# A change to a kernel

A Trainium2 kernel in Tile for eight cores. Each change is traced through the code before it is run; then its result is given, and at the end why.

## The inputs

From the reference program:

~~~python
D_MODEL = 1024
BATCH = 1
SEQ = 512
DEPTH = 1
A_HEADS = 8
A_HEAD_DIM = 64
A_WIDTH = A_HEADS * A_HEAD_DIM
MOBA_BLOCK = 256
MOBA_TOPK = 3
MOBA_QCHUNK = 32
ROPE_THETA = 10000.0
B_HEADS = 4
B_HEAD_DIM = 128
B_WIDTH = B_HEADS * B_HEAD_DIM
MLSTM_CHUNK = 64
CONV_WIDTH = 4
D_FF = ((8 * D_MODEL + 3 * 256 - 1) // (3 * 256)) * 256
NORM_EPS = 1e-6
IN_SIZES = [A_WIDTH, A_WIDTH, A_WIDTH,
            2 * B_WIDTH,
            B_WIDTH, B_WIDTH,
            B_HEADS, B_HEADS,
            D_MODEL, D_MODEL]
IN_WIDTH = sum(IN_SIZES)
IN_SPLITS = [int(s) for s in np.cumsum(IN_SIZES)[:-1]]
kernel_name = "moba_mlstm_gated_hybrid"
_drawn_inputs = setup_float32
def setup_float32(seed: int = 0) -> dict:
    key = jax.random.key(0)
    ks = jax.random.split(key, 16)
    nrm = jax.random.normal
    f32 = jnp.float32
    return {
        "x": nrm(ks[0], (BATCH, SEQ, D_MODEL), f32),
        "norm_mix_g": 1.0 + 0.02 * nrm(ks[1], (DEPTH, D_MODEL), f32),
        "w_in": nrm(ks[2], (DEPTH, D_MODEL, IN_WIDTH), f32) * D_MODEL ** -0.5,
        "conv_w": nrm(ks[3], (DEPTH, CONV_WIDTH, 2 * B_WIDTH), f32) * CONV_WIDTH ** -0.5,
        "b_igate": 0.1 * nrm(ks[4], (DEPTH, B_HEADS), f32),
        "b_fgate": jnp.linspace(3.0, 6.0, B_HEADS, dtype=f32)[None, :] + 0.1 * nrm(ks[5], (DEPTH, B_HEADS), f32),
        "mlstm_norm_g": 1.0 + 0.02 * nrm(ks[6], (DEPTH, B_WIDTH), f32),
        "w_proj_a": nrm(ks[7], (DEPTH, A_WIDTH, D_MODEL), f32) * A_WIDTH ** -0.5,
        "w_proj_b": nrm(ks[8], (DEPTH, B_WIDTH, D_MODEL), f32) * B_WIDTH ** -0.5,
        "w_out": nrm(ks[9], (DEPTH, D_MODEL, D_MODEL), f32) * D_MODEL ** -0.5,
        "norm_ffn_g": 1.0 + 0.02 * nrm(ks[10], (DEPTH, D_MODEL), f32),
        "w_gate_up": nrm(ks[11], (DEPTH, D_MODEL, 2 * D_FF), f32) * D_MODEL ** -0.5,
        "w_down": nrm(ks[12], (DEPTH, D_FF, D_MODEL), f32) * D_FF ** -0.5,
        "norm_final_g": 1.0 + 0.02 * nrm(ks[13], (D_MODEL,), f32),
    }
def setup_float32(seed=0):
    import zlib
    import numpy as np
    out = dict(_drawn_inputs(seed))
    spreads = {}
    factors = {'norm_mix_g': 4.548,
     'b_igate': 64.0,
     'mlstm_norm_g': 21.373,
     'norm_ffn_g': 4.1,
     'norm_final_g': 7.515}
    for name, (base, spread) in spreads.items():
        noise = np.random.default_rng([zlib.crc32(name.encode()), seed]).standard_normal(out[name].shape)
        drawn = base * np.exp(spread * noise) if base else spread * noise
        out[name] = __import__('jax').numpy.asarray(drawn.astype(out[name].dtype))
    for name, factor in factors.items():
        out[name] = (out[name] * factor).astype(out[name].dtype)
    return out
def setup_inputs():
    return {k: jnp.asarray(v).astype(jnp.bfloat16) for k, v in setup_float32(0).items()}
~~~

## The kernel

This version passes the check below. Parts that the changes do not touch are left out, as marked.

~~~python
import ml_dtypes
import numpy as np
import concourse.bass as bass
from concourse import mybir
from concourse.libnrt import PhysicalAddress, get_dma_mask_from_physical, logical_to_physical_core_id
F32 = mybir.dt.float32
BF = mybir.dt.bfloat16
ACT = mybir.ActivationFunctionType
ALU = mybir.AluOpType
AX = mybir.AxisListType
EPS = 1e-6
GROUPS = [list(range(8))]
def input_shard_spec():
    r8 = ("core_a", "core_b", "hbm")
    r4 = ("core_a", "core_b")
    return {
        "b_igate": (None, r4),
        "b_fgate": (None, r4),
        "mlstm_norm_g": (None, r8),
        "w_down": (None, r8, None),
    }
def _tables():
    r = np.arange(128)
    half = 32
    inv = 10000.0 ** (-np.arange(half, dtype=np.float64) / half)
    ang = np.arange(512, dtype=np.float64)[None, :] * inv[r % 32][:, None]
    cos = np.cos(ang)
    sin = np.sin(ang) * np.where((r % 64) < 32, 1.0, -1.0)[:, None]
    swap = np.zeros((128, 128))
    swap[(r // 64) * 64 + (r + 32) % 64, r] = 1.0
    bf = np.concatenate([swap, cos, sin], axis=1)
    both16 = (r[:, None] % 16 == r[None, :] % 16).astype(np.float32)
    return bf.astype(ml_dtypes.bfloat16), both16
def kernel(tc, ins, outs):
    nc = tc.nc
    V, S, G, PE = nc.vector, nc.scalar, nc.gpsimd, nc.tensor
# ... lines 37 to 39 left out
    ENG = mybir.EngineType
    with tc.sbuf_pool(name="sb", bufs=1) as sb, tc.sbuf_pool(name="tmp", bufs=3) as tmp, \
            tc.psum_pool(name="ps", bufs=1) as pp, \
            tc.tile_pool(name="dram", bufs=1, space=bass.MemoryType.DRAM) as dr, \
            tc.manual_schedule(engines={ENG.PE, ENG.DVE, ENG.Activation, ENG.Pool, ENG.SP}):
        def tf(name, shape=(128, 512)):
            return tmp.tile(list(shape), F32, name=name, tag="f")
        def tl(name, shape, dt=BF):
            return sb.tile(shape, dt, name=name)
        def ps(bank, shape=(128, 512), dt=F32):
            return pp.tile(list(shape), dt, name=f"b{bank}", tag=f"b{bank}")
        Ya = tl("Ya", [64, 8, 64])
# ... lines 52 to 55 left out
        Uf = [tl(f"Uf{c}", [128, 2, 8, 64]) for c in range(1, 4)]
        U0 = [tl(f"U0{h}", [128, 8, 64]) for h in range(2)]
        R1 = tl("R1", [128, 4], F32)
# ... lines 59 to 64 left out
        gmr = tl("gmr", [8, 128])
        def ld(dst, src):
            nc.sync.dma_start(out=dst, in_=src)
        ld(gmr[:], ins["norm_mix_g"][0].rearrange("(k p) -> k p", p=128))
        def ldx(q, eng):
            eng.dma_start(out=x_sb[:, :, q * 256:(q + 1) * 256], in_=xv[:, :, q * 256:(q + 1) * 256])
        for q in range(3):
# ... lines 72 to 76 left out
        W = ins["w_in"][0].rearrange("(k p) c -> p k c", p=128)
# ... lines 78 to 89 left out
        xo = tl("xo", [128, 512])
        def ldxo(h):
            ld(xo[h * 64:(h + 1) * 64, :],
               ins["x"][0].rearrange("(j r) c -> j r c", j=4)[:, bass.ds(pid * 16, 16), h * 512:(h + 1) * 512])
# ... lines 94 to 101 left out
        wa = tl("wa", [128, 4, 1024])
        wb = tl("wb", [128, 4, 1024])
        wo = tl("wo", [128, 8, 1024])
# ... lines 105 to 112 left out
        gl16 = tl("gl16", [128, 128])
        gll = tl("gll", [128, 2, 64])
# ... lines 115 to 117 left out
        WG = ins["w_gate_up"][0].rearrange("(k p) c -> p k c", p=128)
        def hold(*aps):
            for a in aps:
                G.memset(a, 0.0)
        def load_mid():
            hold(wa[0:1, 2:4, 0:1], wo[0:1, 0:5, 0:1])
            ld(wa[:, 2:4], Wa[:, 2:4])
            for k in range(0, 4, 2):
                ld(wo[:, k:k + 2], Wo[:, k:k + 2])
            ld(wo[:, 4], Wo[:, 4])
        def load_wo(k):
            hold(wo[0:1, k:k + 1, 0:1])
            ld(wo[:, k], Wo[:, k])
        def load_late(c):
            hold(wg[0:1, c::4, 0:1], wu[0:1, c::4, 0:1])
            for w, o in ((wg, 0), (wu, 2816)):
                ld(w[:, c::4], WG[:, c::4, bass.ds(pid * 352 + o, 352)])
        def load_down():
            G.memset(wd[0:1, :, 0:1], 0.0)
            ld(wd[:, 0:2], ins["w_down"][0][0:256].rearrange("(k p) c -> p k c", p=128))
            ld(wd[0:96, 2], ins["w_down"][0][256:352])
        idb = tl("idb", [128, 128])
        G.memset(idb[:], 1.0)
        G.affine_select(out=idb[:], in_=idb[:], pattern=[[-1, 128]], compare_op=ALU.is_equal,
                        fill=0.0, base=0, channel_multiplier=1)
        ident = idb[:]
# ... lines 144 to 160 left out
        G.dma_start(out=gfr[:], in_=ins["norm_ffn_g"][0].rearrange("(k p) -> k p", p=128))
# ... lines 162 to 164 left out
        mhalf = tl("mhalf", [128, 4], F32)
# ... lines 166 to 170 left out
        G.affine_select(out=trif[:], in_=trif[:], pattern=[[1, 128]], compare_op=ALU.is_ge,
                        fill=0.0, base=0, channel_multiplier=-1)
        mask = tl("mask", [128, 128])
        G.memset(mask[:], 0.0)
        G.affine_select(out=mask[:], in_=mask[:], pattern=[[-1, 128]], compare_op=ALU.is_ge,
                        fill=-1e30, base=0, channel_multiplier=1)
# ... lines 177 to 185 left out
        G.dma_start(out=cf16[:], in_=cf_d[:])
# ... lines 187 to 190 left out
        ) as cc:
# ... lines 192 to 194 left out
            s_u = list(s_u) + [cc.sems[21]]
            def bcast(dst, src, sem, acq, **kw):
                n = cc.remote_dma_broadcast_einops(dst, src, remote_sem=sem, **kw)
                cc.wait_inc(sem, n, acquire=[acq])
            def a2a_rows(dst, src, sem):
                bcast(dst[:], src[:], sem, dst[:], rearrange="R (S p) j f -> S (j p) R f", sizes=dict(S=8, p=16))
            def warm(bank, n):
                wm = ps(bank)
                for _ in range(n):
                    PE.matmul(wm[:], ident, wrm[:], start=True, stop=True)
# ... lines 205 to 237 left out
            G.tensor_scalar(rs8[:], rs[:], 0.125, None, op0=ALU.mult)
            def proj(w, z, ks=range(8)):
                for k in ks:
                    PE.matmul(z[:], w[:, k], uT[:, k], start=(k == 0), stop=(k == 7))
                return z
# ... lines 243 to 245 left out
            PE.transpose(tp[:, 0:4], cwr[:], idb[0:4, 0:4])
            PE.transpose(tp[:, 8:16], gfr[:], idb[0:8, 0:8])
            cw = tl("cw", [128, 4])
            V.tensor_copy(cw[:], tp[:, 0:4])
            gf = tl("gf", [128, 8], F32)
            V.tensor_copy(gf[:], tp[:, 8:16])
            dg = tl("dg", [128, 4, 128])
            G.tensor_tensor(dg[:], ident.unsqueeze(1).to_broadcast([128, 4, 128]),
                            cw[:].unsqueeze(2).to_broadcast([128, 4, 128]), ALU.mult)
            zif = tl("zif", [128, 4, 2], F32)
            zip_ = ps(2, (128, 4, 8))
            for j in range(4):
                for k in range(8):
                    PE.matmul(zip_[:, j], uT[:, k, j * 128:(j + 1) * 128], wif[:, k], start=(k == 0), stop=(k == 7))
            zqk = ps(1)
            proj(wqk, zqk, range(4))
            rbp = ps(3)
            for j in range(4):
                PE.transpose(rbp[:, j * 128:(j + 1) * 128], rs[:, j:j + 1].to_broadcast([128, 128]), identf[:])
            proj(wqk, zqk, range(4, 8))
            V.tensor_tensor(zif[:],
                            zip_[:].rearrange("p j (a h) -> p j a h", a=2)[:, :, :, bass.ds(vhd, 1)]
                            .rearrange("p j a h -> p j (a h)"),
                            rs[:].unsqueeze(2).to_broadcast([128, 4, 2]), ALU.mult)
            xf = tl("xf", [128, 4], F32)
            V.tensor_scalar(xf[:], zif[:, :, 1], bif[:, 1:2], None, op0=ALU.add)
            nab = tl("nab", [128, 4], F32)
            V.scalar_tensor_tensor(nab[:], xf[:], -1.0, xf[:], op0=ALU.mult, op1=ALU.min)
            ef = tl("ef", [128, 4], F32)
            S.activation(ef[:], nab[:], ACT.Exp)
            rb = tl("rb", [128, 512], F32)
            l1 = tl("l1", [128, 4], F32)
            S.activation(l1[:], ef[:], ACT.Ln, bias=1.0)
            S.copy(rb[:], rbp[:])
            S.preload_act_table_set("exp_and_others")
            lf = tl("lf", [128, 4], F32)
            V.scalar_tensor_tensor(lf[:], xf[:], 0.0, l1[:], op0=ALU.min, op1=ALU.subtract)
            inc = tl("inc", [128, 4], F32)
            V.tensor_tensor_scan(inc[:], onesf[:, 0:4], lf[:], 0.0, op0=ALU.mult, op1=ALU.add)
            V.tensor_tensor(zp[:, 3:515], zq1[:], rb[:], ALU.mult)
            g1s = [ps(4, (128, 2, 256)), ps(5, (128, 2, 256))]
            og = tl("og", [128, 4, 64], F32)
            def g1(j):
                for k in range(8):
                    PE.matmul(g1s[j // 2][:, j % 2, 0:192], uT[:, k, j * 128:(j + 1) * 128], w1[:, k],
                              start=(k == 0), stop=(k == 7))
            def vevac(b, i):
                for j in (2 * b, 2 * b + 1) if i == 0 else ():
                    S.activation(vab[:, j, :, 0:64], g1s[b][:, j % 2, 0:128].rearrange("p (a d) -> p a d", a=2),
                                 ACT.Copy, scale=rs[:, j:j + 1])
                for j in (2 * b, 2 * b + 1) if i else ():
                    S.activation(og[:, j], g1s[b][:, j % 2, 128:192], ACT.Tanh, scale=rs05[:, j:j + 1])
            Fp = ps(7)
            PE.matmul(Fp[:, 0:4], trif[:], lf[:], start=True, stop=False)
            PE.matmul(Fp[:, 1:4], onesf[:], inc[:, 0:3], start=False, stop=True)
            g1(0)
            Fs = tl("Fs", [128, 4], F32)
            V.tensor_copy(Fs[:], Fp[:, 0:4])
            aa = tl("aa", [128, 4], F32)
            V.scalar_tensor_tensor(aa[:], zif[:, :, 0], bif[:, 0:1], Fs[:], op0=ALU.add, op1=ALU.subtract)
            abp = ps(2)
            for j in range(4):
                PE.transpose(abp[:, j * 128:(j + 1) * 128], aa[:, j:j + 1].to_broadcast([128, 128]), identf[:])
            cv = ps(6)
            for t in range(4):
                PE.matmul(cv[:], dg[:, t], zp[:, t:t + 512], start=(t == 0), stop=(t == 3))
            ra = tl("ra", [128, 512])
            rbb = tl("rbb", [128, 512])
            V.tensor_tensor(ra[:], zqk[:], cosT, ALU.mult)
            V.tensor_tensor(rbb[:], zqk[:], sinT, ALU.mult)
            rps = [ps(3, (128, 256)), ps(7, (128, 256))]
            for t in range(2):
                PE.matmul(rps[t][:], ident, ra[:, t * 256:(t + 1) * 256], start=True, stop=False)
                PE.matmul(rps[t][:], swap, rbb[:, t * 256:(t + 1) * 256], start=False, stop=True)
            Mb = tl("Mb", [128, 512], F32)
            V.tensor_tensor_scan(Mb[:], zer[:], abp[:], 0.0, op0=ALU.max, op1=ALU.max)
            qT = tl("qT", [64, 512])
            kT = tl("kT", [64, 512])
            th = tf("th")
            S.activation(th[:], cv[:], ACT.Tanh, scale=0.5)
            for t in range(2):
                a, b = slice(t * 256, (t + 1) * 256), slice(256 - t * 256, 512 - t * 256)
                S.copy(qT[:, b], rps[1 - t][0:64])
                V.tensor_tensor(kT[:, a], rps[t][64:128], rb[64:128, a], ALU.mult)
            V.scalar_tensor_tensor(Qk[:, 0], th[:], 1.0, cv[:], op0=ALU.add, op1=ALU.mult)
            g1(1)
            Md = [tl(f"Md{j}", [128, 512 - 128 * j], F32) for j in range(4)]
            Wm = [tl(f"Wm{j}", [128, 512 - 128 * j], F32) for j in range(4)]
            dia = tl("dia", [128, 4, 128], F32)
            for j in range(4):
                n = 512 - 128 * j
                G.affine_select(out=Md[j][:], in_=Mb[:, 128 * j:], pattern=[[1, n]],
                                compare_op=ALU.is_ge, fill=1e30, base=0, channel_multiplier=-1)
                S.activation(Wm[j][:], Md[j][:], ACT.Exp, scale=-1.0, bias=aa[:, j:j + 1])
            for arm in tc.SwitchCoreId([ENG.Pool]):
                peer = logical_to_physical_core_id(arm.logical ^ 1, arm.node_id_4) % 128
# ... lines 342 to 348 left out
            for w in (64, 32, 16):
                G.tensor_tensor(dia[:, :, 0:w], dia[:, :, 0:w], dia[:, :, w:2 * w], ALU.add)
            fm = tl("fm", [128, 4], F32)
            nmx = tl("nmx", [128, 4], F32)
            sps = [ps(1), ps(0), ps(7), ps(2)]
            Ps = [tl(f"P{j}", [128, 128 * (j + 1)]) for j in range(4)]
            for j in range(4):
                n = (j + 1) * 128
                PE.matmul(sps[j][:, 0:n], qT[:, j * 128:n], kT[:, 0:n], start=True, stop=False)
                PE.matmul(sps[j][:, j * 128:n], ident, mask[:], start=False, stop=True)
                V.reduce_max(nmx[:, j:j + 1], sps[j][:, 0:n], axis=AX.X, negate=True)
                if j % 2:
                    V.tensor_tensor(nmx[:, j - 1:j + 1], nmx[:, j - 1:j + 1], rs8[:, j - 1:j + 1], ALU.mult)
                    if j == 3:
                        vevac(0, 0)
                    for i in (j - 1, j):
                        S.activation(Ps[i][:], sps[i][:, 0:(i + 1) * 128], ACT.Exp, scale=rs8[:, i:i + 1],
                                     bias=nmx[:, i:i + 1])
            g1(2)
# ... lines 368 to 371 left out
            for j in range(4):
                PE.matmul(mps[j], Qk[:, bass.ds(1 - par, 1), j * 128:(j + 1) * 128].rearrange("c o n -> c (o n)"),
                          Qk[:, bass.ds(par, 1), 128 * j:].rearrange("c o n -> c (o n)"), start=True, stop=True)
            g1(3)
            for j in (0, 1, 3, 2):
                p = tl(f"Pm{j}", [128, 512 - 128 * j])
                V.scalar_tensor_tensor(p[:], mps[j], csc, Wm[j][:], op0=ALU.mult, op1=ALU.mult)
                Pm.append(p)
                if j == 1:
                    V.tensor_reduce(fm[:], dia[:, :, 0:16], axis=AX.X, op=ALU.add)
                    G.tensor_tensor(fm[:], fm[:], Fs[:], ALU.add)
                    G.tensor_scalar(fm[:], fm[:], -85.0, None, op0=ALU.max)
            Pm = [Pm[0], Pm[1], Pm[3], Pm[2]]
            vevac(1, 0)
            flo = tl("flo", [128, 4], F32)
            S.activation(flo[:], fm[:], ACT.Exp, scale=-1.0)
            vevac(0, 1)
            vevac(1, 1)
            PT = tl("PT", [128, 4, 512])
            pt01 = ps(0, (128, 4, 128), BF)
            pts = [pt01[:, 0:1], pt01[:, 1:3], ps(7, (128, 4, 128), BF)[:, 0:3], ps(2, (128, 4, 128), BF)[:]]
            for j in range(4):
                for s in range(j + 1):
                    PE.transpose(pts[j][:, s], Ps[j][:, s * 128:(s + 1) * 128], ident)
            for j in range(4):
                (V.tensor_copy if j < 3 else S.copy)(PT[:, 0:j + 1, j * 128:(j + 1) * 128], pts[j])
            np_ = ps(3, (128, 4, 128))
            for j in range(4):
                for s in range(j + 1):
                    PE.matmul(np_[:, j, 0:65], Pm[s][:, (j - s) * 128:(j - s + 1) * 128], vab[:, s, 1],
                              start=(s == 0), stop=(s == j))
            wgs = [wgg[:, :, 0:128], wgg[:, :, 128:256]]
            zga = ps(6)
            proj(wgs[0], zga)
            yp = ps(1, (128, 4, 128))
            for j in range(4):
                for s in range(j + 1):
                    PE.matmul(yp[:, j, 0:65], PT[:, s, j * 128:(j + 1) * 128], vab[:, s, 0],
                              start=(s == 0), stop=(s == j))
            zgb = proj(wgs[1], ps(7))
            gts = [tl(f"gt{i}", [128, 8, 64]) for i in range(2)]
            def gate(i, z):
                zg = tf(f"zg{i}")
                V.tensor_tensor(zg[:], z[:], rb[:], ALU.mult)
                S.activation(gts[i][:].rearrange("c s (j p) -> c j s p", j=4),
                             zg[:].rearrange("c (j s p) -> c j s p", j=4, s=8), ACT.Tanh, scale=0.5)
                bcast(Gt[:, :, i], gts[i][:], s_g[i], Gt[:, :, i], rearrange="R c S f -> S c R f")
            den = tl("den", [128, 4, 1], F32)
            V.tensor_tensor(den[:], np_[:, :, 64:65], flo[:].unsqueeze(2), ALU.max)
            V.scalar_tensor_tensor(den[:], np_[:, :, 64:65], -1.0, den[:], op0=ALU.mult, op1=ALU.max)
            rd = tl("rd", [128, 4, 1], F32)
            V.reciprocal(rd[:], den[:])
            V.scalar_tensor_tensor(og[:], og[:], 1.0, gml[:].unsqueeze(1).to_broadcast([128, 4, 64]),
                                   op0=ALU.add, op1=ALU.mult)
            hb = tl("hb", [128, 4, 64], F32)
            V.tensor_tensor(hb[:], np_[:, :, 0:64], rd[:].to_broadcast([128, 4, 64]), ALU.mult)
            hsq = tl("hsq", [128, 4, 64], F32)
            S.activation(hsq[:], hb[:], ACT.Square, scale=2.0 * 128 ** -0.5)
            yb = tl("yb", [128, 4, 64])
            V.tensor_tensor(yb[:], hb[:], og[:], ALU.mult)
            a2a_rows(Yb, yb, s_yb)
            hss = tl("hss", [128, 4, 1], F32)
            V.reduce_sum(hss[:].rearrange("p j o -> p (j o)"), hsq[:], axis=AX.X)
            a2a_rows(Ys, hss, s_ys)
            ry = tl("ry", [128, 4, 1], F32)
            V.reciprocal(ry[:], yp[:, :, 64:65])
            ya = tl("ya", [128, 4, 64])
            V.tensor_tensor(ya[:], yp[:, :, 0:64], ry[:].to_broadcast([128, 4, 64]), ALU.mult)
            a2a_rows(Ya, ya, s_ya)
            load_wo(5)
            load_wo(6)
            sqb = tl("sqb", [64, 4], F32)
            V.tensor_tensor(sqb[:], Ys[:, 0::2, 0], Ys[:, 1::2, 0], ALU.add)
            rsb_ = tl("rsb", [64, 4], F32)
            V.tensor_scalar(sqb[:], sqb[:], 4 * EPS, None, op0=ALU.add)
            G.tensor_tensor(rsb_[:], sqb[:], mhalf[0:64], ALU.pow)
            gate(0, zga)
            dgb = tl("dgb", [64, 4, 64])
            def tr64(bank, src, rhs, eng, name):
                t = ps(bank, (128, 4, 64))
                for f in range(4):
                    PE.matmul(t[:, f], src(f), rhs(f), start=True, stop=True)
                d = tl(name, [128, 4, 64])
                eng(d[:], t[:])
                return d
            def mz(w, yT, z, hf):
                for c in range(4):
                    cc_ = 4 * hf + c
                    for k in range(4):
                        PE.matmul(z[:, c], w[:, k, cc_ * 128:(cc_ + 1) * 128], yT[:, k],
                                  start=(k == 0), stop=(k == 3))
                return z
            hps = [ps(4, (128, 256)), ps(5, (128, 256))]
            for b in range(2):
                PE.matmul(hps[b][:], ident, xo[:, b * 256:(b + 1) * 256], start=True, stop=False)
            yaT = tr64(2, lambda f: Ya[:, 2 * f:2 * f + 2].rearrange("t r d -> t (r d)"),
                       lambda f: idb[0:64, 0:64], S.copy, "yaT")
            gate(1, zgb)
            V.tensor_tensor(dgb[:], idb[0:64, 0:64].unsqueeze(1).to_broadcast([64, 4, 64]),
                            rsb_[:].unsqueeze(2).to_broadcast([64, 4, 64]), ALU.mult)
            load_wo(7)
            load_late(0)
            load_late(1)
            S.preload_act_table_set("silu_and_others")
            za2 = [mz(wa, yaT, ps(0, (128, 4, 64)), 0)]
            ybT = tr64(6, lambda f: Yb[:, 2 * f:2 * f + 2].rearrange("t e d -> t (e d)"),
                       lambda f: dgb[:, f], V.tensor_copy, "ybT")
            za2.append(mz(wa, yaT, ps(1, (128, 4, 64)), 1))
            zb2 = [mz(wb, ybT, ps((7, 3)[hf], (128, 4, 64)), hf) for hf in range(2)]
            ma = tl("ma", [128, 8, 64])
            mb = tl("mb", [128, 8, 64])
            def mstt(dst, hf, r0, z):
                V.scalar_tensor_tensor(dst[:, 4 * hf:4 * hf + 4],
                                       Gt[:, r0 + 2 * hf:r0 + 2 * hf + 2].rearrange("c r i t -> c (r i) t"), 1.0,
                                       z[hf][:], op0=ALU.add, op1=ALU.mult)
            def madd(hf):
                V.tensor_tensor(ma[:, 4 * hf:4 * hf + 4], ma[:, 4 * hf:4 * hf + 4],
                                mb[:, 4 * hf:4 * hf + 4], ALU.add)
            mstt(mb, 0, 0, za2)
            mstt(ma, 0, 4, zb2)
            madd(0)
            mstt(mb, 1, 0, za2)
            mstt(ma, 1, 4, zb2)
            madd(1)
            warm(2, 2)
            for kh in range(2):
                for b in range(2):
                    for k in range(4 * kh, 4 * kh + 4):
                        for h in range(2):
                            PE.matmul(hps[b][h * 64:(h + 1) * 64], ma[:, k],
                                      wo[:, k, h * 512 + b * 256:h * 512 + (b + 1) * 256],
                                      start=False, stop=(k == 7))
            h1b = tl("h1b", [128, 512])
            sq1 = tl("sq1", [128, 2], F32)
            us = [tl(f"us{c}", [128, 2, 64]) for c in range(4)]
            for b in range(2):
                (V.tensor_copy, S.copy)[b](h1b[:, b * 256:(b + 1) * 256], hps[b][:])
            for b in range(2):
                S.activation(junk[:, 0:256], hps[b][:], ACT.Square, accum_out=sq1[:, b:b + 1])
                up = ps((6, 0)[b], (128, 2, 2, 64))
                for i in range(2):
                    c = 2 * b + i
                    PE.matmul(up[:, i].rearrange("p h t -> p (h t)"), h1b[:, c * 128:(c + 1) * 128], ident,
                              start=True, stop=True)
                for i in range(2):
                    c = 2 * b + i
                    hs = [(h, h + 1) for h in range(2)] if c == 0 else [(0, 2)]
                    for h0, h1_ in hs:
                        n = h1_ - h0
                        V.tensor_tensor(us[c][:, h0:h1_].rearrange("f h (p j) -> f h j p", j=4),
                                        up[:, i, h0:h1_].rearrange("f h (j p) -> f h j p", j=4),
                                        gf[:, c + 4 * h0:c + 4 * h1_ - 3:4].unsqueeze(2).unsqueeze(3)
                                        .to_broadcast([128, n, 4, 16]), ALU.mult)
                        if c == 0:
                            bcast(U0[h0][:], us[0][:, h0], s_u[4 * h0], U0[h0][:], repeat="R c f -> S c R f")
                            if h0:
                                load_late(2)
                    if c:
                        bcast(Uf[c - 1][:], us[c][:], s_u[c], Uf[c - 1][:], repeat="R c h f -> S c h R f")
            load_late(3)
            h1 = tl("h1", [128, 512], F32)
            for b in range(2):
                S.copy(h1[:, b * 256:(b + 1) * 256], hps[b][:])
            r1 = tl("r1", [64, 1], F32)
            m1 = tl("m1", [64, 1], F32)
            h1r = tl("h1r", [128, 4, 128], F32)
            h1d = dr.tile([64, 1024], F32, name="h1d")
            ss2 = tl("ss2", [128, 1], F32)
            ss3 = tl("ss3", [64, 1], F32)
            V.tensor_tensor(ss2[:], sq1[:, 0:1], sq1[:, 1:2], ALU.add)
            V.tensor_copy(ss3[:], ss2[64:128])
            V.tensor_tensor(m1[:], ss2[0:64], ss3[:], ALU.add)
            V.tensor_scalar(m1[:], m1[:], 1.0 / 1024, EPS, op0=ALU.mult, op1=ALU.add)
            G.tensor_tensor(r1[:], m1[:], mhalf[0:64, 0:1], ALU.pow)
            bcast(R1[:].unsqueeze(2), r1[:], s_r1, R1[:], repeat="R (j p) f -> S (R p) j f", sizes=dict(j=4))
            load_down()
            for h in range(2):
                ld(h1d[:, h * 512:(h + 1) * 512], h1[h * 64:(h + 1) * 64])
            gfin = ins["norm_final_g"]
            ld(gl16[:], gfin.rearrange("(q o n) -> q o n", q=8, o=1).to_broadcast([8, 16, 128]))
            for j in range(3):
                ld(h1r[:, j], h1d[j * 16:(j + 1) * 16].rearrange("p (q n) -> q p n", q=8))
            for h in range(2):
                ld(h1r[:, 3, h * 64:(h + 1) * 64],
                   h1d[48:64, h * 512:(h + 1) * 512].rearrange("p (q f) -> q p f", q=8))
                ld(gll[:, h], gfin.rearrange("(h q o f) -> h q o f", h=2, q=8, o=1)[h].to_broadcast([8, 16, 64]))
            warm(2, 4)
            zs = {}
            def gate_up(j, c):
                for h in range(2):
                    u = U0[h][:] if c == 0 else Uf[c - 1][:, h]
                    for i, w in ((0, wg), (1, wu)):
                        PE.matmul(zs[j][i][:], u.rearrange("f r (p j) -> f j (r p)", j=4)[:, j], w[:, c + 4 * h],
                                  start=(c == 0 and h == 0), stop=(c == 3 and h == 1))
            def glu(j):
                sg = tf(f"sg{j}", (128, 352))
                S.activation(sg[:], zs[j][0][:], ACT.Silu, scale=R1[:, j:j + 1])
                V.scalar_tensor_tensor(hts[j][:, 0:352], zs[j][1][:], R1[:, j:j + 1], sg[:],
                                       op0=ALU.mult, op1=ALU.mult)
            hT = {}
            def transp(j, bank):
                t = ps(bank, (128, 3, 128), BF)
                for c in range(3):
                    PE.transpose(t[:, c], hts[j][:, c * 128:(c + 1) * 128], ident)
                hT[j] = tl(f"hT{j}", [128, 3, 128])
                V.tensor_copy(hT[j][:], t[:])
            sizes = [128, 128, 96]
            parts = [tl(f"part{j}", [128, 8, 128]) for j in range(3)]
            pl = [tl(f"pl{h}", [128, 512]) for h in range(2)]
            def down(j, c0, n, bank):
                z = ps(bank, (128, n))
                for c in range(3):
                    m = sizes[c]
                    PE.matmul(z[:], hT[j][0:m, c], wd[0:m, c, c0:c0 + n], start=(c == 0), stop=(c == 2))
                return z
            def send(j, h, z, eng):
                eng(parts[j][:, 4 * h:4 * h + 4].rearrange("p q n -> p (q n)"), z[:])
                if h:
                    a2a_rows(Acc[j], parts[j], s_r[j])
            def send_last(h):
                a2a_rows(Al[h], pl[h][:].rearrange("p (q f) -> p q f", q=8), s_r[3 + h])
            h2s, sqs = {}, {}
            def fin1(j, bank):
                fp = ps(bank, (128, 128))
                for r in range(8):
                    PE.matmul(fp[:], ident, Acc[j][:, r], start=(r == 0), stop=(r == 7))
                h2s[j] = tl(f"h2{j}", [128, 128], F32)
                V.tensor_tensor(h2s[j][:], fp[:], h1r[:, j], ALU.add)
                sqs[j] = tl(f"sq2{j}", [128, 1], F32)
                sq2(j)
            def fin1l(bank):
                fp = ps(bank, (128, 128))
                for h in range(2):
                    for r in range(8):
                        PE.matmul(fp[:, h * 64:(h + 1) * 64], ident, Al[h][:, r], start=(r == 0), stop=(r == 7))
                    if h == 0:
                        yield
                h2s[3] = tl("h23", [128, 128], F32)
                V.tensor_tensor(h2s[3][:], fp[:], h1r[:, 3], ALU.add)
                sqs[3] = tl("sq23", [128, 1], F32)
                sq2(3)
            a4s = {}
            def fin1v_a(j):
                a4 = a4s[j] = tl(f"a4{j}", [128, 4, 128], F32)
                V.tensor_tensor(a4[:], Acc[j][:, 0:4], Acc[j][:, 4:8], ALU.add)
                V.tensor_tensor(a4[:, 0:2], a4[:, 0:2], a4[:, 2:4], ALU.add)
            def fin1v_b(j):
                a4 = a4s[j]
                h2s[j] = tl(f"h2{j}", [128, 128], F32)
                V.tensor_tensor(h2s[j][:], a4[:, 0], a4[:, 1], ALU.add)
                V.tensor_tensor(h2s[j][:], h2s[j][:], h1r[:, j], ALU.add)
                sqs[j] = tl(f"sq2{j}", [128, 1], F32)
            def sq2(j):
                S.activation(junk[:, 0:128], h2s[j][:], ACT.Square, accum_out=sqs[j][:])
            def rms(j, bank):
                p = ps(bank, (128, 1))
                PE.matmul(p[:], cf16[:], sqs[j][:], start=True, stop=True)
                r2 = tl(f"r2{j}", [128, 1], F32)
                S.activation(r2[:], p[:], ACT.Abs_reciprocal_sqrt, scale=1.0 / 1024, bias=epsc[:])
                return r2
            def out(j, r2, store=True):
                ob = tl(f"ob{j}", [128, 128])
                gl = gl16[:] if j < 3 else gll[:].rearrange("p h f -> p (h f)")
                V.scalar_tensor_tensor(ob[:], h2s[j][:], r2[:], gl, op0=ALU.mult, op1=ALU.mult)
                for h in ((0,) if j < 3 else (0, 1)):
                    o = OutT[j] if j < 3 else Ol[h]
                    src = ob[:] if j < 3 else ob[:, h * 64:(h + 1) * 64]
                    bcast(o[:].rearrange("p (q n) -> p q n", q=8), src, s_o[j + h], o[:],
                          repeat="R (q p) n -> S (R p) q n", sizes=dict(q=8))
                for h in ((0,) if j < 3 else (0, 1)) if store else ():
                    o = OutT[j] if j < 3 else Ol[h]
                    w = 1024 if j < 3 else 512
                    ld(outs[0][0, j * 128:(j + 1) * 128, h * w:(h + 1) * w], o[:])
            def pair(a, b):
                return ps(a, (128, 352)), ps(b, (128, 352))
            zs[0], zs[1], zs[2] = pair(1, 2), pair(3, 7), pair(6, 0)
            for c in range(4):
                for j in range(3):
                    gate_up(j, c)
                    if c == 3:
                        glu(j)
            zs[3] = pair(4, 5)
            gate_up(3, 0)
            transp(0, 1)
            gate_up(3, 1)
            d = [down(0, 0, 512, 2), down(0, 512, 512, 3)]
            send(0, 0, d[0], S.copy)
            send(0, 1, d[1], V.tensor_copy)
            transp(1, 7)
            gate_up(3, 2)
            transp(2, 6)
            gate_up(3, 3)
            glu(3)
            S.preload_act_table_set("abs_reciprocal_sqrt_and_small")
            d = [down(1, 0, 512, 0), down(1, 512, 512, 1)]
            send(1, 0, d[0], V.tensor_copy)
            send(1, 1, d[1], S.copy)
            fin1v_a(0)
            z20 = down(2, 0, 512, 2)
            transp(3, 7)
            z21 = down(2, 512, 512, 3)
            send(2, 0, z20, S.copy)
            fin1v_b(0)
            send(2, 1, z21, S.copy)
            sq2(0)
            z = down(3, 0, 512, 4)
            S.copy(pl[0][:], z[:])
            send_last(0)
            r20 = rms(0, 6)
            z = [down(3, 512, 256, 5), down(3, 768, 256, 0)]
            V.tensor_copy(pl[1][:, 0:256], z[0][:])
            S.copy(pl[1][:, 256:512], z[1][:])
            send_last(1)
            out(0, r20)
            fin1(1, 1)
            out(1, rms(1, 3))
            fin1(2, 2)
            fl = fin1l(7)
            next(fl)
            r22 = rms(2, 5)
            next(fl, None)
            out(2, r22)
            out(3, rms(3, 6))
~~~

## The check

Each version is built for the chip and then run in the instruction-level simulator with its race detector on. The run must end, and the outputs must be finite and agree with the reference within bounds. A version can fail by a data race, a semaphore race, a deadlock, NaN or inf, wrong values, a read of memory that it has not written, or a refusal by the build. The simulator fills memory that was never written with NaN and refuses most reads of bytes that still belong to an earlier tile. Tile gives a tile its slot at its first write; tiles of one tag take their slots in the order in which the code first writes them, while other ready work may be reordered; a deadlock over slots is found when the kernel is built.

## Change 1, to the kernel above

~~~diff
--- before.py
+++ after.py
@@ -408,13 +408,18 @@
                 for s in range(j + 1):
                     PE.matmul(yp[:, j, 0:65], PT[:, s, j * 128:(j + 1) * 128], vab[:, s, 0],
                               start=(s == 0), stop=(s == j))
-            zgb = proj(wgs[1], ps(7))
+            zgb = [ps(7, (128, 256)), ps(5, (128, 256))]
+            for t in range(2):
+                for k in range(8):
+                    PE.matmul(zgb[t][:], wgs[1][:, k], uT[:, k, t * 256:(t + 1) * 256], start=(k == 0), stop=(k == 7))
             gts = [tl(f"gt{i}", [128, 8, 64]) for i in range(2)]
-            def gate(i, z):
-                zg = tf(f"zg{i}")
-                V.tensor_tensor(zg[:], z[:], rb[:], ALU.mult)
-                S.activation(gts[i][:].rearrange("c s (j p) -> c j s p", j=4),
-                             zg[:].rearrange("c (j s p) -> c j s p", j=4, s=8), ACT.Tanh, scale=0.5)
+            def gate(i, zh):
+                n = 512 // len(zh)
+                for t, z in enumerate(zh):
+                    zg = tf(f"zg{i}{t}", (128, n))
+                    V.tensor_tensor(zg[:], z[:], rb[:, t * n:(t + 1) * n], ALU.mult)
+                    S.activation(gts[i][:].rearrange("c s (j p) -> c j s p", j=4)[:, t * n // 128:(t + 1) * n // 128],
+                                 zg[:].rearrange("c (j s p) -> c j s p", s=8, p=16), ACT.Tanh, scale=0.5)
                 bcast(Gt[:, :, i], gts[i][:], s_g[i], Gt[:, :, i], rearrange="R c S f -> S c R f")
             den = tl("den", [128, 4, 1], F32)
             V.tensor_tensor(den[:], np_[:, :, 64:65], flo[:].unsqueeze(2), ALU.max)
@@ -433,20 +438,23 @@
             hss = tl("hss", [128, 4, 1], F32)
             V.reduce_sum(hss[:].rearrange("p j o -> p (j o)"), hsq[:], axis=AX.X)
             a2a_rows(Ys, hss, s_ys)
+            load_wo(5)
             ry = tl("ry", [128, 4, 1], F32)
             V.reciprocal(ry[:], yp[:, :, 64:65])
             ya = tl("ya", [128, 4, 64])
             V.tensor_tensor(ya[:], yp[:, :, 0:64], ry[:].to_broadcast([128, 4, 64]), ALU.mult)
             a2a_rows(Ya, ya, s_ya)
-            load_wo(5)
             load_wo(6)
             sqb = tl("sqb", [64, 4], F32)
             V.tensor_tensor(sqb[:], Ys[:, 0::2, 0], Ys[:, 1::2, 0], ALU.add)
             rsb_ = tl("rsb", [64, 4], F32)
             V.tensor_scalar(sqb[:], sqb[:], 4 * EPS, None, op0=ALU.add)
             G.tensor_tensor(rsb_[:], sqb[:], mhalf[0:64], ALU.pow)
-            gate(0, zga)
             dgb = tl("dgb", [64, 4, 64])
+            G.tensor_tensor(dgb[:], idb[0:64, 0:64].unsqueeze(1).to_broadcast([64, 4, 64]),
+                            rsb_[:].unsqueeze(2).to_broadcast([64, 4, 64]), ALU.mult)
+            gate(0, [zga])
+            gate(1, zgb)
             def tr64(bank, src, rhs, eng, name):
                 t = ps(bank, (128, 4, 64))
                 for f in range(4):
@@ -461,23 +469,18 @@
                         PE.matmul(z[:, c], w[:, k, cc_ * 128:(cc_ + 1) * 128], yT[:, k],
                                   start=(k == 0), stop=(k == 3))
                 return z
-            hps = [ps(4, (128, 256)), ps(5, (128, 256))]
-            for b in range(2):
-                PE.matmul(hps[b][:], ident, xo[:, b * 256:(b + 1) * 256], start=True, stop=False)
-            yaT = tr64(2, lambda f: Ya[:, 2 * f:2 * f + 2].rearrange("t r d -> t (r d)"),
-                       lambda f: idb[0:64, 0:64], S.copy, "yaT")
-            gate(1, zgb)
-            V.tensor_tensor(dgb[:], idb[0:64, 0:64].unsqueeze(1).to_broadcast([64, 4, 64]),
-                            rsb_[:].unsqueeze(2).to_broadcast([64, 4, 64]), ALU.mult)
             load_wo(7)
             load_late(0)
             load_late(1)
+            yaT = tr64(2, lambda f: Ya[:, 2 * f:2 * f + 2].rearrange("t r d -> t (r d)"),
+                       lambda f: idb[0:64, 0:64], V.tensor_copy, "yaT")
             S.preload_act_table_set("silu_and_others")
-            za2 = [mz(wa, yaT, ps(0, (128, 4, 64)), 0)]
             ybT = tr64(6, lambda f: Yb[:, 2 * f:2 * f + 2].rearrange("t e d -> t (e d)"),
                        lambda f: dgb[:, f], V.tensor_copy, "ybT")
-            za2.append(mz(wa, yaT, ps(1, (128, 4, 64)), 1))
-            zb2 = [mz(wb, ybT, ps((7, 3)[hf], (128, 4, 64)), hf) for hf in range(2)]
+            za2, zb2 = [], []
+            for hf in range(2):
+                za2.append(mz(wa, yaT, ps((0, 1)[hf], (128, 4, 64)), hf))
+                zb2.append(mz(wb, ybT, ps((7, 3)[hf], (128, 4, 64)), hf))
             ma = tl("ma", [128, 8, 64])
             mb = tl("mb", [128, 8, 64])
             def mstt(dst, hf, r0, z):
@@ -493,69 +496,60 @@
             mstt(mb, 1, 0, za2)
             mstt(ma, 1, 4, zb2)
             madd(1)
-            warm(2, 2)
+            pr = [ps(bk, (128, 2, 64)) for bk in (2, 6, 0)]
+            hp = [ps(4, (128, 64))[:]] + [t[:, 0] for t in pr] + [ps(5, (128, 64))[:]] + [t[:, 1] for t in pr]
+            order = (0, 4, 1, 5, 2, 6, 3, 7)
+            for c in order:
+                h = slice(c // 4 * 64, c // 4 * 64 + 64)
+                PE.matmul(hp[c], xo[h, c % 4 * 128:(c % 4 + 1) * 128], idb[h, h], start=(c < 5), stop=False)
             for kh in range(2):
-                for b in range(2):
+                for c in order:
                     for k in range(4 * kh, 4 * kh + 4):
-                        for h in range(2):
-                            PE.matmul(hps[b][h * 64:(h + 1) * 64], ma[:, k],
-                                      wo[:, k, h * 512 + b * 256:h * 512 + (b + 1) * 256],
-                                      start=False, stop=(k == 7))
-            h1b = tl("h1b", [128, 512])
-            sq1 = tl("sq1", [128, 2], F32)
+                        PE.matmul(hp[c], wo[:, k, c * 128:(c + 1) * 128], ma[:, k], start=False, stop=(k == 7))
+            h1b = tl("h1b", [128, 8, 64])
             us = [tl(f"us{c}", [128, 2, 64]) for c in range(4)]
-            for b in range(2):
-                (V.tensor_copy, S.copy)[b](h1b[:, b * 256:(b + 1) * 256], hps[b][:])
-            for b in range(2):
-                S.activation(junk[:, 0:256], hps[b][:], ACT.Square, accum_out=sq1[:, b:b + 1])
-                up = ps((6, 0)[b], (128, 2, 2, 64))
-                for i in range(2):
-                    c = 2 * b + i
-                    PE.matmul(up[:, i].rearrange("p h t -> p (h t)"), h1b[:, c * 128:(c + 1) * 128], ident,
-                              start=True, stop=True)
-                for i in range(2):
-                    c = 2 * b + i
-                    hs = [(h, h + 1) for h in range(2)] if c == 0 else [(0, 2)]
-                    for h0, h1_ in hs:
-                        n = h1_ - h0
-                        V.tensor_tensor(us[c][:, h0:h1_].rearrange("f h (p j) -> f h j p", j=4),
-                                        up[:, i, h0:h1_].rearrange("f h (j p) -> f h j p", j=4),
-                                        gf[:, c + 4 * h0:c + 4 * h1_ - 3:4].unsqueeze(2).unsqueeze(3)
-                                        .to_broadcast([128, n, 4, 16]), ALU.mult)
-                        if c == 0:
-                            bcast(U0[h0][:], us[0][:, h0], s_u[4 * h0], U0[h0][:], repeat="R c f -> S c R f")
-                            if h0:
-                                load_late(2)
+            for c in order:
+                V.tensor_scalar(us[c % 4][:, c // 4].rearrange("f (p j) -> f j p", j=4),
+                                hp[c].rearrange("f (j p) -> f j p", j=4), gf[:, c:c + 1], None, op0=ALU.mult)
+                if c in (0, 4):
+                    S.copy(h1b[:, c], hp[c])
+                    bcast(U0[c // 4][:], us[0][:, c // 4], s_u[c], U0[c // 4][:], repeat="R c f -> S c R f")
                     if c:
-                        bcast(Uf[c - 1][:], us[c][:], s_u[c], Uf[c - 1][:], repeat="R c h f -> S c h R f")
+                        load_late(2)
+                elif c > 4:
+                    S.copy(h1b[:, c - 4::4], pr[c - 5][:])
+                    bcast(Uf[c - 5][:], us[c - 4][:], s_u[c - 4], Uf[c - 5][:], repeat="R c h f -> S c h R f")
             load_late(3)
-            h1 = tl("h1", [128, 512], F32)
-            for b in range(2):
-                S.copy(h1[:, b * 256:(b + 1) * 256], hps[b][:])
+            h1 = tl("h1", [128, 512])
+            sq1 = tl("sq1", [128, 1], F32)
             r1 = tl("r1", [64, 1], F32)
             m1 = tl("m1", [64, 1], F32)
-            h1r = tl("h1r", [128, 4, 128], F32)
-            h1d = dr.tile([64, 1024], F32, name="h1d")
-            ss2 = tl("ss2", [128, 1], F32)
-            ss3 = tl("ss3", [64, 1], F32)
-            V.tensor_tensor(ss2[:], sq1[:, 0:1], sq1[:, 1:2], ALU.add)
-            V.tensor_copy(ss3[:], ss2[64:128])
-            V.tensor_tensor(m1[:], ss2[0:64], ss3[:], ALU.add)
-            V.tensor_scalar(m1[:], m1[:], 1.0 / 1024, EPS, op0=ALU.mult, op1=ALU.add)
-            G.tensor_tensor(r1[:], m1[:], mhalf[0:64, 0:1], ALU.pow)
-            bcast(R1[:].unsqueeze(2), r1[:], s_r1, R1[:], repeat="R (j p) f -> S (R p) j f", sizes=dict(j=4))
-            load_down()
-            for h in range(2):
-                ld(h1d[:, h * 512:(h + 1) * 512], h1[h * 64:(h + 1) * 64])
-            gfin = ins["norm_final_g"]
-            ld(gl16[:], gfin.rearrange("(q o n) -> q o n", q=8, o=1).to_broadcast([8, 16, 128]))
-            for j in range(3):
-                ld(h1r[:, j], h1d[j * 16:(j + 1) * 16].rearrange("p (q n) -> q p n", q=8))
-            for h in range(2):
-                ld(h1r[:, 3, h * 64:(h + 1) * 64],
-                   h1d[48:64, h * 512:(h + 1) * 512].rearrange("p (q f) -> q p f", q=8))
-                ld(gll[:, h], gfin.rearrange("(h q o f) -> h q o f", h=2, q=8, o=1)[h].to_broadcast([8, 16, 64]))
-            warm(2, 4)
+            h1r = tl("h1r", [128, 4, 128])
+            h1d = dr.tile([64, 1024], BF, name="h1d")
+            def token_major():
+                t = ps(4, (128, 512), BF)
+                for c in range(8):
+                    h = slice(c // 4 * 64, c // 4 * 64 + 64)
+                    PE.transpose(t[h, c % 4 * 128:(c % 4 + 1) * 128], h1b[:, c], ident)
+                S.activation(junk[:], t[:], ACT.Square, accum_out=sq1[:])
+                S.copy(h1[:], t[:])
+                ss3 = tl("ss3", [64, 1], F32)
+                V.tensor_copy(ss3[:], sq1[64:128])
+                V.tensor_tensor(m1[:], sq1[0:64], ss3[:], ALU.add)
+                V.tensor_scalar(m1[:], m1[:], 1.0 / 1024, EPS, op0=ALU.mult, op1=ALU.add)
+                G.tensor_tensor(r1[:], m1[:], mhalf[0:64, 0:1], ALU.pow)
+                bcast(R1[:].unsqueeze(2), r1[:], s_r1, R1[:], repeat="R (j p) f -> S (R p) j f", sizes=dict(j=4))
+                load_down()
+                for h in range(2):
+                    ld(h1d[:, h * 512:(h + 1) * 512], h1[h * 64:(h + 1) * 64])
+                gfin = ins["norm_final_g"]
+                ld(gl16[:], gfin.rearrange("(q o n) -> q o n", q=8, o=1).to_broadcast([8, 16, 128]))
+                for j in range(3):
+                    ld(h1r[:, j], h1d[j * 16:(j + 1) * 16].rearrange("p (q n) -> q p n", q=8))
+                for h in range(2):
+                    ld(h1r[:, 3, h * 64:(h + 1) * 64],
+                       h1d[48:64, h * 512:(h + 1) * 512].rearrange("p (q f) -> q p f", q=8))
+                    ld(gll[:, h], gfin.rearrange("(h q o f) -> h q o f", h=2, q=8, o=1)[h].to_broadcast([8, 16, 64]))
             zs = {}
             def gate_up(j, c):
                 for h in range(2):
@@ -629,7 +623,7 @@
                 r2 = tl(f"r2{j}", [128, 1], F32)
                 S.activation(r2[:], p[:], ACT.Abs_reciprocal_sqrt, scale=1.0 / 1024, bias=epsc[:])
                 return r2
-            def out(j, r2, store=True):
+            def out(j, r2):
                 ob = tl(f"ob{j}", [128, 128])
                 gl = gl16[:] if j < 3 else gll[:].rearrange("p h f -> p (h f)")
                 V.scalar_tensor_tensor(ob[:], h2s[j][:], r2[:], gl, op0=ALU.mult, op1=ALU.mult)
@@ -638,10 +632,11 @@
                     src = ob[:] if j < 3 else ob[:, h * 64:(h + 1) * 64]
                     bcast(o[:].rearrange("p (q n) -> p q n", q=8), src, s_o[j + h], o[:],
                           repeat="R (q p) n -> S (R p) q n", sizes=dict(q=8))
-                for h in ((0,) if j < 3 else (0, 1)) if store else ():
+            def store(j, eng):
+                for h in ((0,) if j < 3 else (0, 1)):
                     o = OutT[j] if j < 3 else Ol[h]
                     w = 1024 if j < 3 else 512
-                    ld(outs[0][0, j * 128:(j + 1) * 128, h * w:(h + 1) * w], o[:])
+                    eng.dma_start(out=outs[0][0, j * 128:(j + 1) * 128, h * w:(h + 1) * w], in_=o[:])
             def pair(a, b):
                 return ps(a, (128, 352)), ps(b, (128, 352))
             zs[0], zs[1], zs[2] = pair(1, 2), pair(3, 7), pair(6, 0)
@@ -650,6 +645,8 @@
                     gate_up(j, c)
                     if c == 3:
                         glu(j)
+                if c == 0:
+                    token_major()
             zs[3] = pair(4, 5)
             gate_up(3, 0)
             transp(0, 1)
@@ -684,11 +681,16 @@
             send_last(1)
             out(0, r20)
             fin1(1, 1)
-            out(1, rms(1, 3))
             fin1(2, 2)
+            r21 = rms(1, 3)
             fl = fin1l(7)
             next(fl)
+            out(1, r21)
+            next(fl, None)
             r22 = rms(2, 5)
-            next(fl, None)
+            r23 = rms(3, 6)
             out(2, r22)
-            out(3, rms(3, 6))
+            out(3, r23)
+            for j in range(3):
+                store(j, nc.scalar)
+            store(3, nc.sync)
~~~

### Trace

1. The hunks in order.
 - a) `zgb` becomes two half tiles in banks 7 and 5. `gate` loops over halves, with `zg` from tag "f" (bufs 3).
 - b) `load_wo(5)` moves up. `dgb` moves to Pool, before the gates. Both gates run before `yaT`.
 - c) `hps` is removed. The `yaT` copy goes to VectorE, and the za2/zb2 order changes.
 - d) `warm(2, 2)` is removed. The new `hp` is feature-major in banks 4, 2, 6, 0, 5, with `pr` shared by pairs. `h1b` becomes [128, 8, 64]. The broadcasts of `us` use `s_u[c]` for `U0` and `s_u[c - 4]` for `Uf`.
 - e) `h1`, `h1r` and `h1d` become bf16. `token_major` transposes into bank 4. `sq1` becomes [128, 1]. `warm(2, 4)` is removed.
 - f) `out` loses its store, and `store(j, eng)` is added.
 - g) `token_major()` is called after c == 0 of the gate_up loop.
 - h) The tail is reordered; stores 0 to 2 go to the scalar queue.

2. Gate halves. For `[zga]`, n = 512, the slice of j is 0:4 and `zg` views as [128, 4, 8, 16]. For `zgb`, n = 256; t = 0 gives j 0:2 and rb 0:256, t = 1 gives j 2:4 and rb 256:512. Each pair of shapes matches. The first "f" tiles are th, zg00, zg10, zg11; the fourth takes the slot of th, whose last reader was the `Qk[:, 0]` line. Bank 5 last held `g1s[1]`, read by `vevac(1, 0)` and `vevac(1, 1)`, both earlier in the code. Bank 7 held `pts[2]`, read by the PT copy. This part closes.

3. Pool order. `rsb_` waits for `sqb`, which waits for remote `Ys`, sent by `a2a_rows(Ys, ...)` earlier. `dgb` follows on Pool and reads `rsb_` and `idb`, both in SBUF. The gate broadcasts follow, as they already followed `rsb_`. No peer's `Ys` depends on a gate, so there is no cycle. `dgb` is complete before `ybT` reads it through a tracked dependency.

4. Banks of the mid part. `yaT` is in bank 2 and `ybT` in bank 6, after `zga` is read by gate(0). za2 is in banks 0 and 1; zb2 is in banks 7 and 3, where `zgb[0]` and `np_` are already read. `pr` takes 2, 6 and 0; bank 0 waits for `mstt(mb, 0, 0, za2)`, which the PE queue does not block. Bank 5 waits for the VectorE read in gate(1). No slot cycle appears.

5. Values of `hp`. `hp[0]` is bank 4; 1, 2, 3 are column halves 0 of banks 2, 6, 0; `hp[4]` is bank 5; 5, 6, 7 are halves 1 of banks 2, 6, 0. The order is 0, 4, 1, 5, 2, 6, 3, 7.
 - Start is true for c in 0, 4, 1, 2, 3. In bank 2, c = 1 clears the bits of the whole bank on four quadrants; c = 5 has start False and finds its columns clear, so it overwrites. The Trainium skill's PSUM page gives this as one of its two idioms for shared banks, provided the columns are disjoint: 0:64 and 64:128 are.
 - Then `wo[:, k, c*128...]` by `ma[:, k]` adds k = 0..3 and 4..7, giving feature by token. Feature c*128+p of xo sits in partition half c // 4, column c % 4 * 128 + p. The sums are right if the writes land in order.

6. Do those writes land in order? The residual line is `PE.matmul(hp[c], xo[h, ...], idb[h, h], start=(c < 5), stop=False)`, with h = 0:64 for c < 4 and 64:128 otherwise.
 - First trip, c = 0: rows 0 to 63 of the array, bank 4. Second, c = 4: rows 64 to 127, bank 5. The banks differ.
 - Third, c = 1: rows 0 to 63, bank 2. Fourth, c = 5: rows 64 to 127, bank 2, partitions 0 to 127, columns 64:128.
 - The same pairs follow for c = 2, 6 (bank 6) and c = 3, 7 (bank 0).
 - K is 64 in each, so each is a row tile, chosen by the start partition of `xo` and `idb`. The Trainium skill's TensorE page says matmuls in different row groups run concurrently, starting about 4 ns apart.
 - Its PSUM page says different row tiles may not access one bank at the same time, that software must synchronize them, and that two such writes into one bank and quadrant raise the collision error at 4 or more fp32 columns. Here there are 64 columns.

7. Does anything order c = 1 against c = 5? They are adjacent on the PE queue with no instruction between. The bank tracking gives two TensorE instructions only queue order, which is exactly what is insufficient across row tiles. Disjoint columns do not help, since bank and quadrant are the same. Program-order completion only orders ends; the streams of 64 columns overlap. Nothing printed separates them. In the passing code the printed 64-row matmuls (`qT`, `tr64`, the Qk ones aside) start at partition 0, and its residual used `ident` with K = 128, so this pattern is new. The suspicion stands.

8. VectorE against PE in the shared banks: `hp[1]` is read by `V.tensor_scalar` after all matmuls in code, and c = 5 writes the same tile, so bank tracking makes the read wait for it. VectorE and ScalarE reading `pr[0]` are two engines on one bank, which the tracker serializes. Closed.

9. `us` and the semaphores. `us[c % 4][:, c // 4]` is [128, 64], viewed as [128, 4, 16] on both sides; `gf[:, c:c+1]` is F32. `U0` uses `s_u[0]` and `s_u[4]`; c = 5, 6, 7 use `s_u[1..3]` with `us[1..3]`, fully written by then. `h1b[:, c-4::4]` for c = 5 is chunks 1 and 5, which is the content of `pr[0]`. One broadcast per semaphore, as before.

10. `token_major`. Bank 4 in bf16 takes 1024 bytes per partition. Eight transposes of [128, 64] write partitions 0:64 or 64:128, full K, so these are column tiles. Every chunk of `h1b` is written by c = 7. `sq1[64:128]` to `ss3` is [64, 1]. `R1` is first read in glu at c == 3, and the PE reaches the transposes after c = 0, so no cycle forms. `junk[:]` must have 512 columns; its declaration is left out. The DMAs of `h1d` have bf16 on both sides. Rounding h1 to bf16 costs some accuracy, with no printed bound.

11. Tail. `fin1(1, 1)`, `fin1(2, 2)`, `rms(1, 3)`, `fin1l(7)`, `rms(2, 5)`, `rms(3, 6)` use banks whose readers come earlier. `h2s[3]` is written when the generator finishes, before `rms(3, 6)`. The stores read `OutT` and `Ol` after the broadcasts that acquire them; `nc.scalar` may start DMAs. Closed.

12. Weighing. The remaining parts close apart from `junk`'s unseen shape and bf16 rounding, both minor. The one unclosed access is step 6: adjacent 64-row matmuls from different row tiles into banks 2, 6 and 0, with nothing to separate them. It precedes every later output. The forecast is a PSUM bank conflict; the uncertainty is whether the check models two row tiles of TensorE.

Verdict before the run: it fails with a data race (chance of passing: 40 in 100).

### Result

The version failed with a data race.

~~~text
concourse.bass_interp.WorkerRaceCondition: Worker process crashed during simulation: 1 (exit code 1), 2 (exit code 1), 4 (exit code 1), 5 (exit code 1), 6 (exit code 1), 7 (exit code 1), 8 (exit code 1)
Worker 1 raised bass_rust.PsumBankConflict: PSUM bank conflict (core 0): PE WRITE(b2_1283) and the earlier PE WRITE(b2_1283) both use PSUM bank 3, partitions 0-31, and nothing orders them: the earlier instruction is PE instruction #546 and engine PE is only synchronized with PE instructions through #412. PSUM collision: two Tensor Engine matmuls from different row tiles (stationary operands at SBUF partitions 0 and 64, tiling mode 64x128) write the same PSUM bank quadrant (partitions 0-127 and 0-127) without ordering. The PE array runs different row tiles of one tiling mode concurrently; on tr [cut]
Prior Instruction I-1290 :  PE Matmult out=[dt.float32@b2_1283_set:[[128, 128], [1, 64]]] in=[dt.bfloat16@idb_172_set:[[128, 64], [1, 64]], dt.bfloat16@xo_150_set+128:[[512, 64], [1, 128]]] start_tensor_calc=True stop_tensor_calc=False tile_size=(64, 128) tile_position=(0, 0) ldweights=False  layer=timed_kernel
Current Instruction I-1291 :  PE Matmult out=[dt.float32@b2_1283_set+64:[[128, 128], [1, 64]]] in=[dt.bfloat16@idb_172_set+8256:[[128, 64], [1, 64]], dt.bfloat16@xo_150_set+32896:[[512, 64], [1, 128]]] start_tensor_calc=False stop_tensor_calc=False tile_size=(64, 128) tile_position=(64, 0) ldweights=False  layer=timed_kernel
Prior Instruction Traceback:
File "kernel.py", line 504, in kernel
PE.matmul(hp[c], xo[h, c % 4 * 128:(c % 4 + 1) * 128], idb[h, h], start=(c < 5), stop=False)
Current Instruction Traceback:
File "kernel.py", line 504, in
~~~

## Trying a fix

Steps 6 and 7 found this: I-1290 (c = 1) and I-1291 (c = 5), at row positions 0 and 64, both write `b2_1283`, unordered. Contracting all 128 partitions against `idb[:, h]` removes row tiles and cures banks 6 and 0 too; the other half meets zeros.

~~~diff
--- before.py
+++ after.py
@@ -502,5 +502,5 @@
             for c in order:
                 h = slice(c // 4 * 64, c // 4 * 64 + 64)
-                PE.matmul(hp[c], xo[h, c % 4 * 128:(c % 4 + 1) * 128], idb[h, h], start=(c < 5), stop=False)
+                PE.matmul(hp[c], xo[:, c % 4 * 128:(c % 4 + 1) * 128], idb[:, h], start=(c < 5), stop=False)
             for kh in range(2):
                 for c in order:
~~~

All eight residual matmuls now use the whole array, as the `wo` matmuls after them do, so queue order suffices in each shared bank. Columns `h` of the identity select the same tokens, so values and start flags stay. The wider read covers both loaded halves of `xo`. Left over are `junk` with its unseen width, the bf16 rounding of `h1`, and any later race that the first fault hid; passing remains likely. Chance of passing: 81 in 100.

The patched version stopped with an error in the simulator.

~~~text
concourse.bass_interp.WorkerFailure: Worker process crashed during simulation: 1 (exit code 1), 2 (exit code 1), 4 (exit code 1), 5 (exit code 1), 6 (exit code 1), 7 (exit code 1), 8 (exit code 1)
Worker 1 raised RuntimeError: I-1340: start=False matmul into b2_1283 outside an open accumulation group in that PSUM bank (none started, already stopped, or the data belongs to another group): missing start=True?
(The other workers' errors are in this exception's `raised`, and on stderr.)
~~~

### A second try, on top of the first

The race is gone and an accumulation fault that it hid now shows. I-1340 has `start=False` in `b2_1283`, outside an open group. Counting from I-1290 (c = 1), c = 7 is I-1295 and kh = 0 likely fills I-1296 to I-1327. In kh = 1, c = 1 takes I-1336 to I-1339, the last with k = 7, so I-1340 is k = 4 of c = 5. `stop=(k == 7)` thus closes the bank's group between two chunks that share it and one start. The same happens after c = 2 and c = 3. The repair must stop only in the bank's last chunk: 0, 4, 5, 6 or 7. A new start for c = 5 would instead discard its partial sum.

~~~diff
--- before.py
+++ after.py
@@ -506,5 +506,6 @@
                 for c in order:
                     for k in range(4 * kh, 4 * kh + 4):
-                        PE.matmul(hp[c], wo[:, k, c * 128:(c + 1) * 128], ma[:, k], start=False, stop=(k == 7))
+                        PE.matmul(hp[c], wo[:, k, c * 128:(c + 1) * 128], ma[:, k], start=False,
+                                  stop=(k == 7 and c not in (1, 2, 3))) 
             h1b = tl("h1b", [128, 8, 64])
             us = [tl(f"us{c}", [128, 2, 64]) for c in range(4)]
~~~

Each shared bank now has one start, from c = 1, 2 or 3, and one stop, from c = 5, 6 or 7, which comes last there. `Fp` already works so: its column 0 is read although the stop names columns 1 to 3 only. Banks 4 and 5 keep their own stops. The sums are unchanged. The open risks are `junk`'s unseen width, the bf16 `h1`, and a further fault in the unreached tail. Chance of passing: 82 in 100.

The patched version passed the check.

The run confirms both edits together in the simulator; the patched version was not run on a chip. Contracting all 128 rows cures the race. The later `stop` edit leaves every sum as it was and only quiets the check: it meets the simulator's rule on open groups and mends nothing that a chip would get wrong. The remaining hunks stay as the change wrote them and pass, so the doubts over `junk` and the bf16 `h1` are answered.

## Why change 1 failed

The rule that decides the race is in the message and in the PSUM page that step 6 cites: different row tiles may not access one PSUM bank at the same time, and queue order on TensorE does not prevent it. Before the change, `ident` against all of `xo` kept the residual clear of row tiles.

The second fault has its own rule, which comes from the simulator's message: a matmul called as these are, with `start=False`, needs an open group in its bank, and a stop closes that group for a chunk on the same partitions of the bank, even at other columns. Before the change, the two halves of an `hps` bank lay in different quadrants, partitions 0-63 and 64-127, and the stop of the first half came before the last matmul of the second without a fault.

A chip would be harmed by the race: the PSUM page reports error 1004 for such writes at four or more fp32 columns, and these have 64. The early stop would not harm it, since the same page says that `last_mm` has no observable effect.

The trace in hindsight. The forecast of a race was right, and steps 6 and 7 decided it. Step 10's "so these are column tiles" holds: each transpose takes `h1b[:, c]`, 128 partitions by 64 columns, so it contracts all 128 rows and its 64-partition output starts at partition 0 or 64. Step 5 looked at the start flags of the shared banks and not at their stops, and its "The sums are right if the writes land in order" was not enough for the check. Step 12's "The one unclosed access is step 6" therefore left out a second fault, the stop of c = 1 before c = 5 was finished, which the race hid. Step 12's doubt, "whether the check models two row tiles of TensorE", is settled: it does. Step 10's doubts are settled by the patched version, which keeps the bf16 `h1` and `junk[:]` and passed.

To carry over. When matmuls are split to contract over fewer than 128 partitions, list the start partition of each one's SBUF operands, its tiling mode and its output bank: two of one tiling mode with different start partitions must not write one bank and quadrant with only TensorE queue order between them, even at disjoint columns. Where interleaved chunks, called as these are, share the same partitions of a bank under one start, the simulator wants the stop only on the last matmul into them.
